# A change to a kernel

A Trainium2 kernel in raw Bass. Each change is traced through the code before it is run; then its result is given, and at the end why.

## The inputs

From the reference program:

~~~python
D_MODEL = 1024
BATCH = 1
SEQ = 2048
DEPTH = 1
DEC_BATCH = 8
DEC_SEQ = 8
PAST_LEN = 4096
PAGE_SIZE = 128
SSM_WIDTH = D_MODEL // 2
SSM_GROUP = 16
N_SSM_GROUPS = SSM_WIDTH // SSM_GROUP
SSM_STATE = 64
ATTN_WIDTH = D_MODEL - SSM_WIDTH
HEAD_DIM = 64
N_HEADS = ATTN_WIDTH // HEAD_DIM
N_KV_HEADS = 2
GQA = N_HEADS // N_KV_HEADS
KV_WIDTH = N_KV_HEADS * HEAD_DIM
IN_WIDTH = SSM_WIDTH + ATTN_WIDTH + 2 * KV_WIDTH
WINDOW = 128
BLOCK = 128
NUM_BUCKETS = 32
MAX_DISTANCE = 128
N_EXPERT_GROUPS = 4
EXPERTS_PER_GROUP = 4
N_EXPERTS = N_EXPERT_GROUPS * EXPERTS_PER_GROUP
TOP_K = 2
D_EXPERT = 256
N_MOD = 6
EPS = 1e-6
NEG_INF = -1e30
kernel_name = "hymba_s5_swa_sink_hmoe_decode_step"
~~~

The reference program's inputs, by name, type and shape:

~~~text
x_prompt: float32 [1, 2048, 1024]
x_sample: float32 [8, 8, 1024]
cache_k: float32 [1, 8, 128, 2, 64]
cache_v: float32 [1, 8, 128, 2, 64]
state_ssm_re: float32 [1, 8, 32, 64]
state_ssm_im: float32 [1, 8, 32, 64]
c_prompt: float32 [1, 1024]
c_sample: float32 [8, 1024]
rel_bias_table: float32 [32, 8]
w_ada: float32 [1, 1024, 6144]
b_ada: float32 [1, 6144]
g_pre_mix: float32 [1, 1024]
g_post_mix: float32 [1, 1024]
g_pre_ffn: float32 [1, 1024]
g_post_ffn: float32 [1, 1024]
w_in: float32 [1, 1024, 1280]
ssm_lam_re: float32 [1, 32, 64]
ssm_lam_im: float32 [1, 32, 64]
ssm_log_dt: float32 [1, 32]
ssm_b_re: float32 [1, 32, 64, 16]
ssm_b_im: float32 [1, 32, 64, 16]
ssm_c_re: float32 [1, 32, 16, 64]
ssm_c_im: float32 [1, 32, 16, 64]
ssm_d: float32 [1, 512]
w_glu: float32 [1, 512, 512]
b_glu: float32 [1, 512]
attn_sinks: float32 [1, 8]
g_ssm_out: float32 [1, 512]
g_attn_out: float32 [1, 512]
w_out: float32 [1, 1024, 1024]
w_group_router: float32 [1, 1024, 4]
b_group_router: float32 [1, 4]
w_expert_router: float32 [1, 1024, 4, 4]
b_expert_router: float32 [1, 4, 4]
w_exp_gate: float32 [1, 16, 1024, 256]
w_exp_up: float32 [1, 16, 1024, 256]
w_exp_down: float32 [1, 16, 256, 1024]
~~~

## The kernel

This version passes the check below. Parts that the changes do not touch are left out, as marked.

~~~python
import math
from contextlib import ExitStack
import numpy as np
import concourse.bass as bass
from concourse import mybir
F32 = mybir.dt.float32
F32R = mybir.dt.float32r
BF16 = mybir.dt.bfloat16
I32 = mybir.dt.int32
U32 = mybir.dt.uint32
ALU = mybir.AluOpType
ACT = mybir.ActivationFunctionType
AX = mybir.AxisListType
P = 128
D = 1024
# ... lines 16 to 20 left out
NT = NPT + 1
# ... lines 22 to 33 left out
NE, EPG, NEG_ = 16, 4, 4
# ... lines 35 to 66 left out
class Routing:
# ... lines 68 to 70 left out
        self.wgu, self.wd, self.o = own("wgu", 0, [P, 12 * D]), own("wd", 12, [P, 6 * D]), own("o", 18, [P, 2, D])
# ... lines 72 to 75 left out
    def constants(self, s):
        self.first_gu = [s.sem(f"first_gu{e}") for e in range(NSL)]
        self.x2_stored, self.hn_stored = s.sem("x2_stored"), s.sem("hn_stored")
        self.rc, self.before = (s.stack.enter_context(s.nc.sbuf_tensor(f"route_{n}", [P, w], F32, side="right")) for n, w in (("rc", RCW), ("before", P)))
    def load_first(self, sp, T, experts):
        slots = self.wgu[:, :].rearrange("p (s k f) -> p s k f", s=NSL, k=KD)
        for e in experts:
            for half, name in enumerate(("w_exp_gate", "w_exp_up")):
                view = T[name].rearrange("a e (p k) f -> p (a e) k f", p=P)
                sp.dma_start(slots[:, e, :, half * DE:(half + 1) * DE], view[:, e, :, :]).then_inc(self.first_gu[e], 16)
class Steps:
    def __init__(self, eng, sem):
        self.eng, self.sem, self.base, self.n = eng, sem, 0, 0
    def then(self, ins):
        ins.then_inc(self.sem, 1)
        self.n += 1
        self.eng.wait_ge(self.sem, self.base + self.n)
    def mark(self, ins):
        ins.then_inc(self.sem, 1)
        self.n += 1
# ... lines 96 to 124 left out
def front(nc, T, top, cT):
    with Stage(nc, top, "fr") as s:
# ... lines 127 to 175 left out
        stored = [s.sem("st_even"), s.sem("st_odd")]
# ... lines 177 to 179 left out
        reduced, sins, step, pstep, e_ready, singles = (s.sem(n) for n in ("reduced", "sins", "step", "pstep", "e_ready", "singles"))
# ... lines 181 to 276 left out
        def _(pool):
# ... lines 278 to 302 left out
            for c in range(NCK):
# ... lines 304 to 312 left out
                nc.gpsimd.tensor_tensor(R(b, "MS").rearrange("p g (t c) -> p g t c", t=L), a, d, ALU.subtract).then_inc(tab_p, 1)
# ... lines 314 to 356 left out
            def out(t):
                act.wait_ge(rstd_ready, t + 2 if t else 1)
                if t:
                    act.wait_ge(stored[(t + 1) % 2], (t + 1) // 2 * 16)
                for c, (c0, n) in enumerate(cols):
                    act.wait_ge(mm_done, t * 3 + c + 1)
                    A(proj[:, (t + 1) % 2, c0:c0 + n], ps_m[:, c, 0:n], ACT.Copy, scale=st[:, (t + 1 if t else 0) % 4, 3:4]).then_inc(out_a, 1)
# ... lines 364 to 420 left out
        def _(pe):
# ... lines 422 to 459 left out
            def product(t):
                pe.wait_ge(moved_v, t * 2 + 2)
                for c, (c0, n) in enumerate(cols):
# ... lines 463 to 467 left out
                    if t == 1 and c == 0:
                        pe.wait_ge(s_out, SAMPLE_OUT)
                        for b, (b0, n) in enumerate(cols):
                            nc.tensor.matmul(ps_x[:, b, 0:n], ident[0:SR, NS:NS + 1].broadcast_to([SR, P]), proj[0:SR, 0, b0:b0 + n], start=True, stop=True).then_inc(s_mm, 1)
# ... lines 472 to 537 left out
        def _(dve):
# ... lines 539 to 543 left out
            def tt(out, a, b, op):
                then(vec.tensor_tensor(out, a, b, op))
            def stt(out, a, c, b, o1, o2):
                then(vec.scalar_tensor_tensor(out, a, c, b, o1, o2))
            def low(k):
                dve.wait_ge(rounded, k + 1)
                vec.scalar_tensor_tensor(wlo[:, k, :], raw[k], gcol[:, k:k + 1], whi[:, k, :].bitcast(F32), ALU.mult, ALU.subtract).then_inc(rest, 1)
# ... lines 551 to 569 left out
            def move(t):
                for h in range(2):
                    part = slice(4 * h, 4 * h + 4)
                    dve.wait_ge(moved_a, t * 2 + h + 1)
                    vec.tensor_tensor(lo[:, t % 2, part, :], ps_t[:, h, :].rearrange("p (k n) -> p k n", k=4),
                                      hi[:, t % 2, part, :].bitcast(F32), ALU.subtract).then_inc(moved_v, 1)
# ... lines 576 to 618 left out
            def angles():
# ... lines 620 to 632 left out
                dve.sem_inc(prepared, 1)
# ... lines 634 to 650 left out
                dve.sem_inc(reduced, 1)
# ... lines 652 to 677 left out
            def inputs():
# ... lines 679 to 703 left out
                dve.sem_inc(singles, 1)
            def turns(levels):
# ... lines 706 to 725 left out
                if levels[-1] == 8:
                    ts(ES[:, :, :, :], Ea[:, :, NG:, :], sgn[:, 0:1], None, ALU.mult, ALU.bypass)
                    dve.sem_inc(e_ready, 1)
# ... lines 729 to 734 left out
            def tables(c):
# ... lines 736 to 753 left out
                dve.sem_inc(mats, 1)
# ... lines 755 to 760 left out
                vec.tensor_tensor(R(b, "COS").rearrange("p g (a b) -> p g a b", a=16), x_, y_, ALU.subtract).then_inc(tab_v, 1)
# ... lines 762 to 813 left out
    half = NBUCKET // 2
# ... lines 815 to 822 left out
class AttentionBias:
# ... lines 824 to 835 left out
    def negate(self, nc, dve):
        dve.wait_ge(self.loaded, 32)
        dve.wait_ge(self.masked, 1)
        nc.vector.tensor_scalar(self.neg[:, :, :], self.tab[:, :].unsqueeze(1).broadcast_to([NBUCKET + 1, COPIES, NH]), -1.0, None, ALU.mult).then_inc(self.negated, 1)
# ... lines 840 to 902 left out
def s5(nc, T, top, cT, first, proj_stored):
    with Stage(nc, top, "s5") as s:
# ... lines 905 to 1012 left out
            def out(g):
                act.wait_ge(y_done, g + 1)
                if g >= 2:
                    act.wait_ge(y_flipped, g - 1)
                C(yT[:, g % 2, :], ps_v[:, 0:NCH + DB], ACT.Copy).then_inc(yT_ready, 1)
# ... lines 1018 to 1128 left out
        def _(dve):
# ... lines 1130 to 1141 left out
            def scan(g):
# ... lines 1143 to 1156 left out
                vec.tensor_tensor_scan(G[:, par, :], r8[:, g:g + 1].broadcast_to([P, NCH]), w1[:, par, :], 0.0, ALU.mult, ALU.add).then_inc(g_ready, 1)
# ... lines 1158 to 1263 left out
def attention(nc, T, top, mw, first, early, staging):
# ... lines 1265 to 1267 left out
    with Stage(nc, top, "at") as s:
# ... lines 1269 to 1284 left out
        (in_even, in_odd, sunk, q_flipped, k_flipped, q_moved, k_moved, summed, o_moved, scored, biased, shifted, exped, es_ready, turned, pt_a, pt_v,
         attended, den, rden, o_out, st_even, st_odd) = (s.sem(n) for n in (
# ... lines 1287 to 1422 left out
        def _(dve):
# ... lines 1424 to 1470 left out
            def out(p):
                dve.wait_ge(rden, p + 1)
                dve.wait_ge(attended, p + 1)
                if ORDER[p] == "S":
                    for half, bank in enumerate((ps_o, ps_q)):
                        c = slice(half * NKV, (half + 1) * NKV)
                        last = vec.tensor_tensor(s_o[:, c, :, :].rearrange("p k b d -> p k (b d)"), bank[:, :].rearrange("p (k m) -> p k m", k=NKV),
                                                 rd[:, p % 2, c].unsqueeze(2).broadcast_to([P, NKV, 4 * HD]), ALU.mult)
                    last.then_inc(o_out, 1)
                else:
                    t = ORDER[p]
                    if t >= 2:
                        dve.wait_ge(tile_out[t % 2], t // 2 * 16)
                    vec.tensor_tensor(o[:, t % 2, :].rearrange("p (k g d) -> p k g d", k=NKV, g=GQ), ps_o[:, :].rearrange("p (g k d) -> p k g d", g=GQ, k=NKV),
                                      rd[:, p % 2, :].rearrange("p (k g) -> p k g", k=NKV).unsqueeze(3).broadcast_to([P, NKV, GQ, HD]), ALU.mult).then_inc(o_out, 1)
# ... lines 1486 to 1645 left out
def mixing(nc, T, top, m, lg, plan, ident):
    with Stage(nc, top, "mx") as s:
# ... lines 1648 to 1658 left out
        half = s.sb("half", [P, 2])
# ... lines 1660 to 1663 left out
        S = {n: s.sem(n) for n in names}
        blk = s.block()
        HALF = NPT // 2
        LAST = NT - 1
# ... lines 1668 to 1673 left out
        def run(eng, step, pairs=HALF - 1):
# ... lines 1675 to 1688 left out
        def _(sp):
# ... lines 1690 to 1713 left out
            def step(before2, before, tile, after, after2):
                if after2:
                    load_ya(after2)
                if before:
                    store(before)
                    clear(before.t)
                    if after:
                        load_x(after)
            for n in ("stx_even", "stx_odd", "sth_even", "sth_odd"):
                sp.sem_inc(S[n], 16)
            for n in ("in_even", "in_odd"):
                sp.sem_inc(S[n], 32)
# ... lines 1726 to 1749 left out
        def _(pool):
            nc.gpsimd.memset(half[:, :], -0.5).then_inc(S["halved"], 1)
            pool.wait_ge(S["halved"], 1)
            def power(u, src, col, n, scales, part, ready):
                pool.wait_ge(S[src], u.t + 1)
                pool.sem_inc(S["passed"], 1)
# ... lines 1756 to 1766 left out
            def step(before2, before, tile, after, after2):
                if before:
                    norms_out(before)
                if after:
                    norms_in(after)
# ... lines 1772 to 1775 left out
        def _(act):
# ... lines 1777 to 1811 left out
            def step(before2, before, tile, after, after2):
                if before:
                    square_mix(before)
                if after:
                    square_attn(after)
                if after2:
                    gelu_square(after2)
                if before:
                    square_x2(before)
                if after:
                    glu(after, after2)
                else:
                    square_mix(tile)
                if before:
                    move(before, hnT, "n_flipped", "n_moved_a")
                if after2:
                    round_z(after2)
                if before:
                    parts(before)
                if after:
                    round_h(after)
            for n in ("sq_ready", "th1_ready"):
                act.sem_inc(S[n], 2)
# ... lines 1835 to 1842 left out
            end = Tile(0, LAST)
            act.dma_start(x2v[:, LAST:LAST + 1, :], x[:, end.par, :].unsqueeze(1)).then_inc(plan.x2_stored, 16)
            act.wait_ge(S["hn_ready"], NT)
            act.dma_start(hnv[:, LAST:LAST + 1, :], hn[:, end.par, :].unsqueeze(1)).then_inc(plan.hn_stored, 16)
# ... lines 1847 to 1850 left out
        def _(dve):
# ... lines 1852 to 1860 left out
            def move_z(u, hi=zT[:, :, :], lo=z_lo[:, :, :]):
                dve.wait_ge(S["z_hi"], u.t + 1)
                vec.tensor_tensor(lo, ps_z[:, :].rearrange("p (k n) -> p k n", k=4), hi.bitcast(F32), ALU.subtract).then_inc(S["z_moved"], 1)
            def move_h(u):
                for h in range(2):
                    part = slice(4 * h, 4 * h + 4)
                    dve.wait_ge(S["h_moved_a"], u.t * 2 + h + 1)
                    vec.tensor_tensor(h_lo[:, part, :], ps_t[:, h, :].rearrange("p (k n) -> p k n", k=4), hT[:, part, :].bitcast(F32),
                                      ALU.subtract).then_inc(S["h_moved_v"], 1)
# ... lines 1870 to 1909 left out
            def step(before2, before, tile, after, after2):
                if before:
                    residual(before)
                if after:
                    glu(after, after2)
                if before:
                    modulated(before)
                if after2:
                    gelu_product(after2)
                if after:
                    norms(after)
                if before2:
                    logits(before2)
                if before:
                    move(before, hnT, "n_flipped", "n_moved_v")
                if after2:
                    move_z(after2)
                if after:
                    move_h(after)
            for n, k in (("z_ready", 1), ("glu_used", 1), ("mix_used", 2), ("lg_used", 1), ("g_step", 2), ("w_ready", 2)):
                dve.sem_inc(S[n], k)
# ... lines 1931 to 1952 left out
        def _(pe):
# ... lines 1954 to 2005 left out
            def step(before2, before, tile, after, after2):
                if after and before:
                    glu(after, before2)
                mix(tile, 0)
                if before2:
                    fold(before2, after)
                mix(tile, 1)
                if before:
                    flip_n(before)
                if after2:
                    flip_z(after2)
                if before:
                    route(before)
                if after:
                    flip_h(after)
# ... lines 2021 to 2026 left out
            end = Tile(0, LAST)
            for h in range(2):
                pe.wait_ge(S["hn_ready"], LAST + 1) if h else pe.wait_ge(S["hn_first"], 1)
                for k in range(4):
                    last = nc.tensor.transpose(ps_t[:, h, k * P:(k + 1) * P], hn[:, end.par, (4 * h + k) * P:(4 * h + k + 1) * P], ident[:, :])
                last.then_inc(S["n_flipped" if h else "n_first"], 1)
            fold(Tile(0, LAST - 1))
            route(Tile(0, LAST))
# ... lines 2035 to 2049 stand in the diff
PW = KD * 2 * DE // PARTS
MAGIC_R = 12582912.0
RC = {}
_at = 0
for _n, _w in (("iota", P), ("tile", 2 * NT), ("order", 4), ("keep", NE * NT), ("q", 1), ("valid", NT), ("dump", 2 * NT), ("tau", NTILE), ("least", NE), ("half_tile", NHALF), ("half", NHALF), ("place", NTILE), ("nowhere", 1)):
    RC[_n] = (_at, _w)
    _at += _w
RCW = _at
def routing_constants():
# ... lines 2059 to 2065 stand in the diff
    dump[NS:, :, NT - 1] = NSLOT
    parts["valid"], parts["dump"] = valid, dump.reshape(P, -1)
    return np.concatenate([parts[n] for n in RC], 1).astype(np.float32)
def moe(nc, T, top, lg, plan_in):
    E16 = [P, NT, NE]
    with Stage(nc, top, "ex") as s:
        rc, before = plan_in.rc, plan_in.before
# ... lines 2073 to 2084 left out
        nt, end, begin = s.sb("nt", [P, NE]), s.sb("end", [P, NE]), s.sb("begin", [P, NE])
# ... lines 2086 to 2092 left out
        used, odd, odd_end, odd_at, end_row, top_row = (s.sb(n, [P, NE]) for n in ("used", "odd", "odd_end", "odd_at", "end_row", "top_row"))
        ones16 = s.sb("ones16", [P, NE])
        wgu, wd = plan_in.wgu, plan_in.wd
# ... lines 2096 to 2102 left out
        Tq = x_bf[:, 2 * NT * P:2 * NT * (P + 2 * NTILE)].rearrange("p (t a n) -> p t a n", a=2, n=NTILE)
# ... lines 2104 to 2112 left out
        cmp = gates[0:1, 0:NWHOLE * NE].rearrange("p (t e) -> p t e", e=NE)
        o, free = plan_in.o, s.sb("free", [16, 4])
# ... lines 2115 to 2131 stand in the diff
                 "sg_ready a_ready a_flipped a_moved d_done o_out_a st_even st_odd").split()
        S = {n: s.sem(n) for n in names}
        ps_r, ps_c, ps_i = ps_o[:, 0:NT * NE], ps_o[:, 512:512 + NT * NE], ps_a[:, 0:2 * NTILE]
        C = {n: rc[:, a:a + w] for n, (a, w) in RC.items()}
        half = lambda n: slice(0, NT) if n == 0 else slice(NT, 2 * NT)
        blk = s.block()
        for n in range(U):
            for name in ("gu", "d", "x"):
# ... lines 2140 to 2145 left out
        for e in range(NSL):
            S["first_gu", e], S["first_d", e] = plan_in.first_gu[e], s.sem(f"first_d{e}")
        for n in range(NT):
# ... lines 2149 to 2155 stand in the diff
        yv = T["o_y_prompt"].rearrange("a (n p) d -> p (a n) d", p=P)
        rows_of = lambda t: slice(0, NS) if t == LAST else slice(0, P)
        sem = lambda name, par: S[f"{name}_{'odd' if par else 'even'}"]
        gv, uv = (T[n].rearrange("a e (p k) f -> p (a e) k f", p=P) for n in ("w_exp_gate", "w_exp_up"))
        dv = T["w_exp_down"].rearrange("a e (k p) n -> p (a e) k n", p=P)
        gu_slots = wgu[:, :].rearrange("p (s k f) -> p s k f", s=NSL, k=KD)
        d_slots = wd[:, :].rearrange("p (s k f) -> p s k f", s=NSL, k=2)
        spare = lambda a, n: a[:, 4 * n:4 * n + 4, :].rearrange("p a d -> p (a d)").rearrange("p (k f) -> p k f", k=KD)
        gu_rooms = [[gu_slots[:, 0, :, :]] + [spare(a, n) for n in range(2) for a in (spare_hi, spare_lo)], [gu_slots[:, n, :, :] for n in (1, 2)]]
        d_rooms = [[d_slots[:, 0, :, :]] + [a[:, :, :] for a in wd_spare], [d_slots[:, n, :, :] for n in (1, 2)]]
        gu_of, d_of = lambda step, side: gu_rooms[side][step % GU_RING[side]], lambda step, side: d_rooms[side][step % D_RING[side]]
# ... lines 2167 to 2175 stand in the diff
            plan_in.load_first(sp, T, range(NSL - 1, NSL))
            sp.wait_ge(plan_in.hn_stored, 16)
            sp.dma_start(w5_rest[:, :, :], w_row5[:, 6:8, :]).then_inc(S["w5_in"], 16)
            sp.wait_ge(S["mm5"], 1)
            for e in range(NSL):
                sp.dma_start(d_slots[:, e, :, :], dv[:, e, :, :]).then_inc(S["first_d", e], 16)
# ... lines 2182 to 2186 left out
            def expert(t):
                e = sp.value_load(plan[0:1, 0, bass.ds(t, 1)], min_val=0, max_val=NE - 1)
                fresh = sp.value_load(plan[0:1, 1, bass.ds(t, 1)], min_val=0, max_val=1)
                return e, fresh, sp.value_load(plan[0:1, 2, bass.ds(t, 1)], min_val=0, max_val=NSL - 1)
            def gate_up_weights(t, n):
                e, fresh, slot = expert(t)
                sp.wait_ge(S["w_split"], t * PARTS + PARTS)
                for half, view in enumerate((gv, uv)):
                    sp.dma_start(gu_slots[:, bass.ds(slot, 1), :, half * DE:(half + 1) * DE], view[:, bass.ds(e, 1), :, :], cond=fresh).then_inc(S["gu", n], 16)
            def down_weights(t, n):
# ... lines 2197 to 2207 stand in the diff
                for n in range(U):
                    gate_up_weights(i * U + n + AHEAD, (n + AHEAD) % U)
                    down_weights(i * U + n, n)
            def load_x2(t):
                R = rows_of(t)
                sp.dma_start(x2_of(t)[R, :], T["x2"][t * P:t * P + R.stop, :]).then_inc(S["x2", t], 16)
            def half_expert(step, side, always):
                h = step + side * NPAIR
                e = sp.value_load(plan_h[0:1, 0, h:h + 1], min_val=0, max_val=NE - 1)
                return e, {} if always else {"cond": sp.value_load(plan_h[0:1, 1, h:h + 1], min_val=0, max_val=1)}
            def half_gate_up(step, side):
                ring = GU_RING[side]
                e, there = half_expert(step, side, side == 0 and 1 <= step < ring)
                if step >= ring:
                    sp.wait_ge(S["gu_done"], NWHOLE + step - ring + 1)
                elif side or step == 0:
                    sp.wait_ge(S["w_split"], (NWHOLE + NSL) * PARTS)
                else:
                    sp.wait_ge(S["gu_done"], NWHOLE - 1 if step < 3 else NWHOLE)
                for half, view in enumerate((gv, uv)):
                    sp.dma_start(gu_of(step, side)[:, :, half * DE:(half + 1) * DE].unsqueeze(1), view[:, bass.ds(e, 1), :, :], **there).then_inc(S["half_gu", side, step % ring], 16)
            def half_down(step, side):
                ring = D_RING[side]
                e, there = half_expert(step, side, side == 0 and 1 <= step < ring)
                if step >= ring:
                    sp.wait_ge(S["d_done"], NSL + NWHOLE + step - ring + 1)
                elif side or step == 0:
                    sp.wait_ge(S["d_split"], 2 * NWHOLE)
                else:
                    sp.wait_ge(S["d_done"], NSL + NWHOLE)
                sp.dma_start(d_of(step, side).unsqueeze(1), dv[:, bass.ds(e, 1), :, :], **there).then_inc(S["half_d", side, step % ring], 16)
            def load_x2_past(step, tiles):
# ... lines 2240 to 2250 stand in the diff
            half_gate_up(1, 1)
            half_gate_up(1, 0)
# ... lines 2253 to 2258 left out
            for step in range(NPAIR):
                if step == 0:
                    half_down(1, 0)
                    half_down(2, 0)
# ... lines 2263 to 2276 stand in the diff
            def load_f(t):
                R = rows_of(t)
                sp.dma_start(f_of(t)[R, :], T["acc"][t * P:t * P + R.stop, :]).then_inc(S["f", t], 16)
# ... lines 2280 to 2287 stand in the diff
                    for b in range(DB):
                        sp.dma_start(G2[b * DT:(b + 1) * DT, 1, :], mod_row(T, 5, 1 + b, DT)).then_inc(S["G2_samples"], 16)
            sp.wait_ge(S["y_out"], NT * 16)
        @blk.gpsimd
        def _(pool):
            pool.dma_start(free[0:16, 0:2], T["rconst"][0:16, 0:2]).then_inc(S["st_even"], 16)
            pool.dma_start(free[0:16, 2:4], T["rconst"][0:16, 2:4]).then_inc(S["st_odd"], 16)
# ... lines 2295 to 2303 left out
            chain = Steps(pool, S["weighed"])
# ... lines 2305 to 2326 left out
            for t in range(NTILE):
                if t + 2 < NTILE:
                    weigh(t + 2)
# ... lines 2330 to 2337 stand in the diff
                nc.gpsimd.tensor_tensor(f_of(t), f_of(t), x2_of(t), ALU.add).then_inc(S["y_pool"], 1)
        @blk.scalar
        def _(act):
            act.sem_inc(S["o_out_a"], 2)
# ... lines 2342 to 2350 left out
            def round_w(t, par, parts, slot):
                for c in parts:
                    A(w_hi[:, par, c * PW:(c + 1) * PW], wgu[:, bass.ds(slot * (KD * 2 * DE) + c * PW, PW)], ACT.Copy).then_inc(S["w_rounded"], 1)
            def weights_of(t, n, q):
                act.wait_ge(S["gu", n], q * 32 + 32)
# ... lines 2356 to 2362 left out
            def round_d(t, n, q, slot):
                act.wait_ge(S["d", n], q * 16 + 16)
                for k in range(2):
                    A(wd_hi[:, k, :], wd[:, bass.ds(slot * (2 * D) + k * D, D)], ACT.Copy).then_inc(S["d_rounded"], 1)
            def slot_of(t):
                return act.value_load(plan[0:1, 2, bass.ds(t, 1)], min_val=0, max_val=NSL - 1)
            def out(t, par, q):
                act.wait_ge(S["d_done"], t + NSL + 1)
                act.wait_ge(sem("st", par), q * 16 + 16)
                for c in range(2):
                    A(o[:, par, c * 512:(c + 1) * 512], ps_o[:, c * 512:(c + 1) * 512], ACT.Copy).then_inc(S["o_out_a"], 1)
            act.wait_ge(S["first_gu", 0], 32)
# ... lines 2375 to 2378 left out
            for n in range(2):
# ... lines 2380 to 2384 left out
                A(Tq[:, half(n), 0, :], hits[n], ACT.Copy, scale=C["q"]).then_inc(S["numbered"], 1)
            move_x(0, 0)
            act.wait_ge(S["planned"], 1)
            for e in range(1, NSL):
                act.wait_ge(S["first_gu", e], 32)
# ... lines 2390 to 2396 left out
            for e in range(NSL):
                act.wait_ge(S["first_d", e], 16)
            round_d(0, 0, 0, 0)
            move_a(0)
            def step(t, k, i, more=True):
                par = k % 2
                gate(t, par)
                if more:
                    move_x(t + 2, par)
                    slot = weights_of(t + 2, (k + 2) % U, i + (k + 2) // U)
                    round_w(t + 2, par, range(PARTS // 2), slot)
                out(t - 1, 1 - par, i * (U // 2) + (k - 1) // 2)
                move_a(t)
                round_d(t, k % U, i + k // U, slot_of(t))
                if more:
                    round_w(t + 2, par, range(PARTS // 2, PARTS), slot)
# ... lines 2413 to 2419 stand in the diff
                    A(xT_whole[t % 2][:, 4 * h:4 * h + 4, :], ps_t[:, h, :].rearrange("p (k n) -> p k n", k=4), ACT.Copy).then_inc(S["x_moved_a"], 1)
            for t in range(NWHOLE - 2, NTILE):
                gate(t, t % 2)
                if t + 2 < NTILE:
                    move_x_whole(t + 2)
                out(t - 1, (t - 1) % 2, (t - 1) // 2)
                if t < NWHOLE:
                    move_a(t)
                    round_d(t, t % U, t // U, slot_of(t))
# ... lines 2429 to 2435 stand in the diff
            act.wait_ge(S["x_moved_a"], 2 * NTILE)
            act.wait_ge(S["G2_in"], 16)
            A(ps_gain, G2[:, 0, :], ACT.Copy).then_inc(S["gain_moved"], 1)
            def root(t):
                R = rows_of(t)
                act.wait_ge(S["f", t], 16)
                A(junk[R, :], f_of(t)[R, :], ACT.Square, accum_out=norm[R, t, 0:1]).then_inc(S["summed"], 1)
                act.wait_ge(S["summed"], t + 1)
                A(norm[R, t, 1:2], norm[R, t, 0:1], ACT.Sqrt, scale=1.0 / D, bias=eps[R, :]).then_inc(S["rooted"], 1)
            def store_y(t):
# ... lines 2446 to 2450 left out
                act.dma_start(dst, f_of(t)[rows_of(t), :]).then_inc(S["y_out"], 16)
# ... lines 2452 to 2458 left out
        def _(dve):
            vec = nc.vector
            dve.sem_inc(S["w_split"], NSL * PARTS)
            chain = Steps(dve, S["step"])
# ... lines 2463 to 2480 left out
            vec.tensor_tensor(ex[:, :, :], gl, over4(mg), ALU.subtract).then_inc(S["de"], 1)
# ... lines 2482 to 2488 left out
            vec.tensor_tensor(e2, m2, m1, ALU.subtract).then_inc(S["de"], 1)
# ... lines 2490 to 2498 left out
            chain.then(vec.reciprocal(gp, gp))
            ts(den, e2, 1.0, None, ALU.add, ALU.bypass)
            chain.then(vec.reciprocal(den, den))
# ... lines 2502 to 2504 left out
            counts = prod[:, 1, :, :].rearrange("p t e -> p (t e)").rearrange("p (e t) -> p e t", e=NE)
            chain.then(vec.tensor_copy(counts, ps_c.rearrange("p (t e) -> p e t", t=NT)))
            chain.then(vec.tensor_tensor_scan(sumt[:, :, :].rearrange("p e t -> p (e t)"), C["keep"], counts.rearrange("p e t -> p (e t)"), 0.0, ALU.mult, ALU.add))
            ts(nt[:, :], sumt[:, :, NT - 1], 1.0 / P, (HROWS - 1.0) / P - 0.5 + 0.5 / P, ALU.mult, ALU.add)
# ... lines 2509 to 2515 stand in the diff
            chain.mark(vec.tensor_scalar(odd[:, :], odd[:, :], 0.5, None, ALU.is_ge))
            chain.mark(vec.tensor_scalar(end_row[:, :], end[:, :], float(P), None, ALU.mult))
            chain.then(vec.tensor_scalar(top_row[:, :], end[:, NE - 1:NE].broadcast_to([P, NE]), float(P), float(SPLIT_AT), ALU.mult, ALU.max))
            chain.then(vec.tensor_tensor_scan(odd_end[:, :], ones16[:, :], odd[:, :], 0.0, ALU.mult, ALU.add))
            chain.mark(vec.tensor_tensor(top_row[:, :], top_row[:, :], end_row[:, :], ALU.subtract))
            tt(odd_at[:, :], odd_end[:, :], odd[:, :], ALU.subtract)
            chain.mark(vec.scalar_tensor_tensor(odd_at[:, :], odd_at[:, :], float(HROWS), top_row[:, :], ALU.mult, ALU.add))
            tt(sumt[:, :, :], sumt[:, :, :], counts, ALU.subtract)
            tt(sumt[:, :, :], sumt[:, :, :], begin[:, :].unsqueeze(2).broadcast_to([P, NE, NT]), ALU.add)
            tt(slot[:, :, :], sumt[:, :, :].rearrange("p e t -> p t e"), ps_r.rearrange("p (t e) -> p t e", t=NT), ALU.add)
            beyond, by_tile = prod[:, 0, :, :], lambda a: a[:, :].unsqueeze(1).broadcast_to([P, NT, NE])
            tt(beyond, slot[:, :, :], by_tile(end_row), ALU.is_ge)
# ... lines 2528 to 2538 left out
            dve.sem_inc(S["tailed"], 1)
# ... lines 2540 to 2545 left out
            for n in range(2):
                vec.tensor_tensor(hits[n], st_[:, half(n)].unsqueeze(2).broadcast_to(wide_t), C["tau"].unsqueeze(1).broadcast_to(wide_t), ALU.is_equal).then_inc(S["hit"], 1)
            dve.wait_ge(plan_in.x2_stored, 16)
            dve.wait_ge(S["hit"], 2)
            vec.tensor_tensor(Tq[:, half(1), 1, :], hits[1], C["tile"][:, half(1)].unsqueeze(2).broadcast_to(wide_t), ALU.mult).then_inc(S["tiled_late"], 1)
            for n in range(2):
                vec.tensor_tensor(Pm[:, half(n), :], sp_[:, half(n)].unsqueeze(2).broadcast_to(wide_p), C["iota"].unsqueeze(1).broadcast_to(wide_p), ALU.is_equal).then_inc(S["matched"], 1)
            def split_w(t, par, parts, slot):
                for c in parts:
                    dve.wait_ge(S["w_rounded"], t * PARTS + c + 1)
                    vec.tensor_tensor(w_lo[:, par, c * PW:(c + 1) * PW], wgu[:, bass.ds(slot * (KD * 2 * DE) + c * PW, PW)],
                                      w_hi[:, par, c * PW:(c + 1) * PW].bitcast(F32), ALU.subtract).then_inc(S["w_split"], 1)
            split_w(0, 0, range(1), 0)
            dve.wait_ge(S["turned"], 1)
            chain.then(vec.tensor_copy(rowf[:, :], ps_i[:, NTILE:]))
            chain.then(vec.scalar_tensor_tensor(rowf[:, :], rowf[:, :], float(P), ps_i[:, 0:NTILE], ALU.mult, ALU.add))
            vec.tensor_scalar(rows[:, :], rowf[:, :], -1.0, 0.0, ALU.add, ALU.max).then_inc(S["rows_ready"], 1)
            by_expert = lambda a: a[0:1, :].unsqueeze(1)
            tt(cmp[:, :, :], C["tau"][0:1, 0:NWHOLE].unsqueeze(2).broadcast_to([1, NWHOLE, NE]), by_expert(end).broadcast_to([1, NWHOLE, NE]), ALU.is_ge)
            ts(none[:, :], rowf[:, :], 0.0, None, ALU.is_equal, ALU.bypass)
            chain.then(vec.scalar_tensor_tensor(none[:, :], none[:, :], C["nowhere"], rowf[:, :], ALU.mult, ALU.add))
            vec.tensor_scalar(to[:, :], none[:, :], -1.0, None, ALU.add).then_inc(S["to_ready"], 1)
# ... lines 2568 to 2578 stand in the diff
            chain.then(vec.scalar_tensor_tensor(slot_w, slot_w, -float(NSL), order, ALU.mult, ALU.add))
            vec.tensor_copy(plan[:, :, :], et[:, 0:3, :]).then_inc(S["planned"], 1)
            dve.wait_ge(S["planned"], 1)
            def move_x(t, par):
                for h in range(2):
                    part = slice(4 * h, 4 * h + 4)
                    dve.wait_ge(S["x_moved_a"], t * 2 + h + 1)
                    vec.tensor_tensor(x_lo[par][:, part, :], ps_t[:, h, :].rearrange("p (k n) -> p k n", k=4), xT[par][:, part, :].bitcast(F32),
                                      ALU.subtract).then_inc(S["x_moved_v"], 1)
            def split_d(t, slot):
                dve.wait_ge(S["a_moved"], t + 1)
                vec.scalar_tensor_tensor(a_lo[:, :, :], ps_a[:, 0:2 * P].rearrange("p (k n) -> p k n", k=2), 0.5, a_hi[:, :, :].bitcast(F32), ALU.mult, ALU.subtract).then_inc(S["a_split"], 1)
                for k in range(2):
                    dve.wait_ge(S["d_rounded"], t * 2 + k + 1)
                    vec.tensor_tensor(wd_lo[:, k, :], wd[:, bass.ds(slot * (2 * D) + k * D, D)], wd_hi[:, k, :].bitcast(F32), ALU.subtract).then_inc(S["d_split"], 1)
# ... lines 2594 to 2603 left out
                tt(cmp_h[:, 0, :, :], C["half_tile"][0:1, :].unsqueeze(2).broadcast_to(wide_h), by_expert(end).broadcast_to(wide_h), ALU.is_ge)
# ... lines 2605 to 2637 left out
            def step(t, k, i, more=True):
                par = k % 2
                own = slot_of(t)
                gate(t, k % U)
                if more:
                    move_x(t + 2, par)
                    slot = slot_of(t + 2)
                    split_w(t + 2, par, range(PARTS // 2), slot)
                split_d(t, own)
                if more:
                    split_w(t + 2, par, range(PARTS // 2, PARTS), slot)
# ... lines 2649 to 2656 stand in the diff
                R = rows_of(t)
                dve.wait_ge(S["rooted"], t + 1)
# ... lines 2659 to 2661 left out
                if t in BY_POOL:
                    vec.scalar_tensor_tensor(f_of(t), f_of(t), norm[R, t, 2:3], gain, ALU.mult, ALU.mult).then_inc(S["gained"], 1)
                    return
                vec.scalar_tensor_tensor(ps_f[R, :], f_of(t)[R, :], norm[R, t, 2:3], gain, ALU.mult, ALU.mult).then_inc(S["g_ready"], 1)
# ... lines 2666 to 2668 left out
                vec.tensor_tensor(f_of(t)[R, :], ps_f[R, :], x2_of(t)[R, :], ALU.add).then_inc(S["y_ready"], 1)
# ... lines 2670 to 2675 left out
        def _(pe):
            pe.sem_inc(S["d_done"], NSL)
# ... lines 2678 to 2694 left out
            def flip_x(t, n, q, first=False):
                pe.wait_ge(S["x", n], q * 16 + 16)
                if not first:
                    pe.wait_ge(S["x_moved_v"], t * 2)
                for k in range(KD):
                    last = nc.tensor.transpose(ps_t[:, k // 4, k % 4 * P:(k % 4 + 1) * P], x_columns(n, k), ident[:, :])
                last.then_inc(S["x_flipped"], 1)
            def gate_up(t, n):
                pe.wait_ge(S["x_moved_v"], t * 2 + 2)
                pe.wait_ge(S["w_split"], (t + NSL + 1) * PARTS)
# ... lines 2705 to 2721 left out
                        last = three_products(nc, ps_o[:, at], a_hi[:, k, :], a_lo[:, k, :], wd_hi[:, k, at], wd_lo[:, k, at], k == 0, k == 1)
                last.then_inc(S["d_done"], 1)
# ... lines 2724 to 2731 stand in the diff
            flip_x(0, 0, 0, True)
            flip_x(1, 1, 0)
            gate_up(0, 0)
            flip_x(2, 2, 0)
            flip_a(0)
            pe.wait_ge(S["mod5"], 1)
            with pe.Fori(0, NWHOLE // U - 1) as i:
                steps(i * U, i, U)
            def flip_x_whole(t):
                pe.wait_ge(S["x", t % U], (t // U + 1) * 16)
                pe.wait_ge(*((S["x_moved_v"], t * 2) if t == NWHOLE else (S["x_moved_a"], t * 2)))
# ... lines 2743 to 2745 left out
            def gate_up_halves(t):
# ... lines 2747 to 2750 left out
                for k in range(KD):
                    for side in range(2):
                        rows = slice(side * HROWS, (side + 1) * HROWS)
                        last = nc.tensor.matmul(ps_h[rows, t % 2, :], xT_whole[t % 2][:, k, rows], gu_of(step, side)[:, k, :], start=(k == 0), stop=(k == KD - 1))
                last.then_inc(S["gu_done"], 1)
            def down_halves(t):
                pe.wait_ge(S["a_moved"], t + 1)
                step = t - NWHOLE
                for side, ring in enumerate(D_RING):
                    pe.wait_ge(S["half_d", side, step % ring], (step // ring + 1) * 16)
                for c in range(2):
                    at = slice(c * 512, (c + 1) * 512)
                    pe.wait_ge(S["o_out_a"], t * 2 + c + 1)
                    for k in range(2):
                        for side in range(2):
# ... lines 2766 to 2772 stand in the diff
                else:
                    gate_up_halves(t)
                if t + 2 < NTILE:
                    flip_x_whole(t + 2)
                if t <= NWHOLE:
# ... lines 2778 to 2781 left out
            down_halves(NTILE - 1)
def constants():
    q = np.arange(P)
# ... lines 2785 to 2841 left out
~~~

## The check

Each version is built for the chip and then run in the instruction-level simulator with its race detector on. The run must end, and the outputs must be finite and agree with the reference within bounds. A version can fail by a data race, a semaphore race, a deadlock, NaN or inf, wrong values, a read of memory that it has not written, or a refusal by the build. The simulator fills memory that was never written with NaN and refuses most reads of bytes that still belong to an earlier tile.

## Change 1, to the kernel above

~~~diff
--- before.py
+++ after.py
@@ -2035,15 +2035,16 @@
             fold(Tile(0, LAST))
 PAIRS = 2 * (SEQ + NS)
 HROWS = P // 2
-NWHOLE, NPAIR = 32, 10
+NWHOLE, NPAIR = 33, 8
 NHALF, SPLIT_AT = 2 * NPAIR, NWHOLE * P
 NTILE = NWHOLE + NPAIR
 NSLOT = NTILE * P
 NSL = 3
 U = 4
+NLOOP = (NWHOLE // U - 1) * U
 NKEPT = 0
 GU_RING, D_RING = (5, 2), (3, 2)
-assert max(2 * z + (PAIRS + (HROWS - 1) * (NE - z)) // HROWS for z in range(NSL + 1)) - 2 * NWHOLE <= NHALF and NE <= NHALF
+assert max(2 * z + (PAIRS + (HROWS - 1) * (NE - z)) // HROWS for z in range(2)) - 2 * NWHOLE <= NHALF and NE <= NHALF
 LAG = 3
 AHEAD = 2
 PARTS = 4
@@ -2059,7 +2060,7 @@
     q = np.arange(P)
     parts = {"iota": np.tile(np.arange(P), (P, 1)), "tile": np.tile(np.arange(NT), (P, 2)), "order": np.tile([8, 4, 2, 1], (P, 1)),
              "keep": np.tile((np.arange(NT) > 0).astype(int), (P, NE)), "q": q[:, None] + 1, "nowhere": q[:, None] + TOK + 1, "place": np.arange(NTILE) * P + q[:, None], "tau": np.tile(np.arange(NTILE), (P, 1)),
-             "least": np.tile(np.arange(NE) < NSL, (P, 1)), "half_tile": np.tile(NWHOLE + np.arange(NHALF) // 2, (P, 1)), "half": np.tile(np.arange(NHALF), (P, 1))}
+             "least": np.tile(np.arange(NE) < 1, (P, 1)), "half_tile": np.tile(NWHOLE + np.arange(NHALF) // 2, (P, 1)), "half": np.tile(np.arange(NHALF), (P, 1))}
     valid = np.ones((P, NT))
     valid[NS:, NT - 1] = 0
     dump = np.zeros((P, 2, NT))
@@ -2115,17 +2116,17 @@
         o_all, TE = o[:, :, :].rearrange("p n d -> p (n d)"), NT * NE
         OH, prod = (o_all[:, n * 2 * TE:(n + 1) * 2 * TE].rearrange("p (k t e) -> p k t e", k=2, e=NE) for n in range(2))
         cmp_h = o_all[0:1, 0:2 * NHALF * NE].rearrange("p (a h e) -> p a h e", a=2, e=NE)
-        hits = [o_all[:, a:a + NT * NTILE // 2].bitcast(BF16).rearrange("p (t n) -> p t n", n=NTILE) for a in (6 * TE, 2 * TE)]
+        hits = [o_all[:, a:a + (NT * NTILE + 1) // 2].bitcast(BF16)[:, 0:NT * NTILE].rearrange("p (t n) -> p t n", n=NTILE) for a in (6 * TE, 2 * TE)]
         sumt, slot = o_all[:, 4 * TE:5 * TE].rearrange("p (e t) -> p e t", t=NT), o_all[:, 5 * TE:6 * TE].rearrange("p (t e) -> p t e", e=NE)
         ps_t, ps_h, ps_a, ps_o = s.ps("ps_t", [P, 2, 512]), s.ps("ps_h", [P, 2, 512]), s.ps("ps_a", [P, 512]), s.ps("ps_o", [P, D])
         G2 = wd[:, 4 * D:6 * D].rearrange("p (n d) -> p n d", d=D)
         spare_hi, spare_lo = (nc.alloc_sbuf_tensor_at(f"ex_spare{n}", [P, 8, D], F32, offset=at) for n, at in enumerate((at_hi, at_lo)))
         x2_first, row5 = own("x2_first", at_x_lo, [P, D]), own("row5", at_row5, [P, 768])
-        x2_of = lambda t: x2_first[:, :] if t < 1 else wgu[:, (t - 1) * D:t * D] if t < 5 else spare_hi[:, t - 5, :] if t < 9 else spare_lo[:, t - 9, :] if t < 13 else wgu[:, (t - 9) * D:(t - 8) * D]
+        x2_of = lambda t: x2_first[:, :] if t < 1 else spare_hi[:, t + 3, :] if t < 5 else spare_lo[:, t - 1, :] if t < 9 else wgu[:, (t - 9) * D:(t - 8) * D]
         w5 = lambda k: wd[:, k * D:(k + 1) * D] if k < 6 else w5_rest[:, k - 6, :]
         bias5, gain5, c5 = row5[:, 0:256], row5[:, 256:512], row5[:, 512:768].rearrange("p (k n) -> p k n", k=KD)
         norm, eps = s.sb("norm", [P, NT, 3]), s.sb("eps", [P, 1])
-        f_of = lambda t: spare_hi[:, t + 4, :] if t < 4 else spare_lo[:, t, :] if t < 8 else wgu[:, t * D:(t + 1) * D] if t < 12 else x[:, t - 12, 0:D] if t < 16 else wd[:, 2 * D:3 * D]
+        f_of = lambda t: spare_hi[:, t, :] if t < 4 else spare_lo[:, t - 4, :] if t < 8 else wgu[:, t * D:(t + 1) * D] if t < 12 else x[:, t - 12, 0:D] if t < 16 else wd[:, 2 * D:3 * D]
         ps_gain, ps_f = (a[:, :, :].rearrange("p n d -> p (n d)") for a in (ps_t, ps_h))
         junk = wd[:, 3 * D:4 * D]
         names = ("halved G2_in G2_samples eps_set warm tailed hit tiled tiled_late numbered tail_out weighed wt_ready to_ready summed rooted rstd gained gain_moved y_pool g_ready y_ready y_out cleared5 consts5 w5_in mm5 mod5 row5 out5 ident_in step de exped hot counted planned matched turned rows_ready x_flipped x_moved_a x_moved_v w_rounded w_split d_rounded d_split a_split gu_done th_ready "
@@ -2149,7 +2150,7 @@
             S["f", n] = s.sem(f"f{n}")
         for t in range(NKEPT, NT):
             S["x2", t] = s.sem(f"x2_{t}")
-        HT = NTILE // 2
+        EVEN, ODD = (NTILE + 1) // 2, NTILE // 2
         LAST = NT - 1
         BY_POOL = [t for t in range(NKEPT, LAST) if t % 3]
         BY_DVE = [t for t in range(NT) if t not in BY_POOL]
@@ -2167,9 +2168,8 @@
         @blk.sync
         def _(sp):
             w_row5 = T["w_ada"][0, :, 5 * D:6 * D].rearrange("(k p) n -> p k n", p=P)
-            for n in range(NSL):
-                sp.sem_inc(S["gu", n], 32)
-                sp.sem_inc(S["d", n], 16)
+            sp.sem_inc(S["gu", 0], 32)
+            sp.sem_inc(S["d", 0], 16)
             sp.dma_start(ident[:, :], T["ident"]).then_inc(S["ident_in"], 16)
             sp.dma_start(wd[:, :].rearrange("p (k n) -> p k n", n=D), w_row5[:, 0:6, :]).then_inc(S["w5_in"], 16)
             sp.dma_start(c5, T["cT"].rearrange("p (k n) -> p k n", k=KD)).then_inc(S["w5_in"], 16)
@@ -2197,11 +2197,14 @@
                 e, fresh, slot = expert(t)
                 sp.wait_ge(S["d_done"], t + 1)
                 sp.dma_start(d_slots[:, bass.ds(slot, 1), :, :], dv[:, bass.ds(e, 1), :, :], cond=fresh).then_inc(S["d", n], 16)
-            for t in range(U):
-                if t + AHEAD >= NSL:
-                    gate_up_weights(t + AHEAD, (t + AHEAD) % U)
-                if t >= NSL:
-                    down_weights(t, t)
+            for t in range(1, NSL):
+                sp.wait_ge(S["first_gu", t], 32)
+                gate_up_weights(t, t)
+            for t in range(1, U):
+                gate_up_weights(t + AHEAD, (t + AHEAD) % U)
+                if t < NSL:
+                    sp.wait_ge(S["first_d", t], 16)
+                down_weights(t, t)
                 if t == 1:
                     store_row5()
             with sp.Fori(1, NWHOLE // U - 1) as i:
@@ -2240,11 +2243,10 @@
                 sp.wait_ge(S["gu_done"], NWHOLE + step + 1)
                 for t in tiles:
                     load_x2(t)
-            for n in range(U):
-                t = NWHOLE - U + n
+            for t in range(NLOOP, NWHOLE):
                 if t + AHEAD < NWHOLE:
-                    gate_up_weights(t + AHEAD, (n + AHEAD) % U)
-                down_weights(t, n)
+                    gate_up_weights(t + AHEAD, (t + AHEAD) % U)
+                down_weights(t, t % U)
             sp.wait_ge(S["halved"], 1)
             half_gate_up(0, 0)
             half_gate_up(0, 1)
@@ -2263,14 +2265,14 @@
                 for side in (1, 0):
                     if step + GU_RING[side] < NPAIR:
                         half_gate_up(step + GU_RING[side], side)
-                if step == 5:
-                    load_x2_past(5, range(0, 5))
+                if step == 3:
+                    load_x2_past(3, range(0, 5))
+                elif step == 4:
+                    load_x2_past(4, range(5, 9))
+                elif step == 5:
+                    load_x2_past(5, range(9, 13))
                 elif step == 6:
-                    load_x2_past(6, range(5, 9))
-                elif step == 7:
-                    load_x2_past(7, range(9, 13))
-                elif step == 8:
-                    load_x2_past(8, range(13, NT))
+                    load_x2_past(6, range(13, NT))
                 for side in (1, 0):
                     if step + D_RING[side] < NPAIR:
                         half_down(step + D_RING[side], side)
@@ -2280,8 +2282,8 @@
             sp.wait_ge(S["d_done"], NSL + NTILE)
             sp.wait_ge(S["out5"], 4 * 16)
             sp.dma_start(G2[:, 0, :], mod_row(T, 5)).then_inc(S["G2_in"], 16)
-            sp.wait_ge(S["st_even"], (HT + 1) * 16)
-            sp.wait_ge(S["st_odd"], (HT + 1) * 16)
+            sp.wait_ge(S["st_even"], (EVEN + 1) * 16)
+            sp.wait_ge(S["st_odd"], (ODD + 1) * 16)
             for t in range(NT):
                 load_f(t)
                 if t == 8:
@@ -2330,8 +2332,8 @@
                 if t + 2 < NTILE - U:
                     refill(t + 2)
                 store(t)
-            pool.wait_ge(S["st_even"], (HT + 1) * 16)
-            pool.wait_ge(S["st_odd"], (HT + 1) * 16)
+            pool.wait_ge(S["st_even"], (EVEN + 1) * 16)
+            pool.wait_ge(S["st_odd"], (ODD + 1) * 16)
             for n, t in enumerate(BY_POOL):
                 pool.wait_ge(S["x2", t], 16)
                 pool.wait_ge(S["gained"], n + 1)
@@ -2413,7 +2415,8 @@
             with act.Fori(0, NWHOLE // U - 1) as i:
                 for k in range(1, U + 1):
                     step(i * U + k, k, i)
-            step(NWHOLE - U + 1, 1, NWHOLE // U - 1)
+            for t in range(NLOOP + 1, NWHOLE - 2):
+                step(t, t - NLOOP, NLOOP // U)
             def move_x_whole(t):
                 act.wait_ge(S["x_flipped"], t + 1)
                 for h in range(2):
@@ -2429,7 +2432,7 @@
                 else:
                     act.wait_ge(S["a_flipped"], t + 1)
                     A(aT[:, :, :], ps_a[:, 0:2 * P].rearrange("p (k n) -> p k n", k=2), ACT.Copy, scale=0.5).then_inc(S["a_moved"], 1)
-            out(NTILE - 1, 1, HT - 1)
+            out(NTILE - 1, (NTILE - 1) % 2, (NTILE - 1) // 2)
             act.wait_ge(S["eps_set"], 1)
             A(norm[:, 0, 1:2], eps[:, :], ACT.Sqrt).then_inc(S["warm"], 1)
             act.wait_ge(S["warm"], 1)
@@ -2509,7 +2512,6 @@
             ts(nt[:, :], nt[:, :], MAGIC_R, None, ALU.add, ALU.bypass)
             chain.then(vec.scalar_tensor_tensor(nt[:, :], nt[:, :], -MAGIC_R, C["least"], ALU.add, ALU.max))
             chain.mark(vec.scalar_tensor_tensor(odd[:, :], nt[:, :], -float(P), sumt[:, :, NT - 1], ALU.mult, ALU.add))
-            chain.mark(vec.tensor_scalar(used[:, :], nt[:, :], 0.5, None, ALU.is_ge))
             chain.then(vec.tensor_tensor_scan(end[:, :], ones16[:, :], nt[:, :], 0.0, ALU.mult, ALU.add))
             tt(begin[:, :], end[:, :], nt[:, :], ALU.subtract)
             ts(begin[:, :], begin[:, :], float(P), None, ALU.mult, ALU.bypass)
@@ -2568,11 +2570,15 @@
             expert, fresh, slot_w, order = (et[:, n, :] for n in range(4))
             red(expert, cmp[:, :, :], ALU.add)
             ts(expert, expert, NE - 1.0, None, ALU.min, ALU.bypass)
+            tt(used[0:1, :], end[0:1, :], end[0:1, NE - 1:NE].broadcast_to([1, NE]), ALU.is_lt)
+            chain.then(vec.scalar_tensor_tensor(used[0:1, :], nt[0:1, :], 0.5, used[0:1, :], ALU.is_ge, ALU.mult))
             tt(cmp[:, :, :], cmp[:, :, :], by_expert(used).broadcast_to([1, NWHOLE, NE]), ALU.mult)
             red(order, cmp[:, :, :], ALU.add)
             chain.mark(vec.memset(fresh[:, 0:1], 0.0))
+            tt(slot_w, expert, order, ALU.subtract)
             tt(fresh[:, 1:], order[:, 1:], order[:, 0:NWHOLE - 1], ALU.not_equal)
-            chain.mark(vec.scalar_tensor_tensor(fresh, order, NSL - 0.5, fresh, ALU.is_gt, ALU.mult))
+            chain.then(vec.scalar_tensor_tensor(slot_w, order, 1.0 - NSL, slot_w, ALU.add, ALU.max))
+            chain.then(vec.scalar_tensor_tensor(fresh, slot_w, 0.5, fresh, ALU.is_gt, ALU.mult))
             ts(slot_w, order, 1.0 / NSL, 0.5 / NSL - 0.5, ALU.mult, ALU.add)
             ts(slot_w, slot_w, MAGIC_R, None, ALU.add, ALU.bypass)
             ts(slot_w, slot_w, -MAGIC_R, None, ALU.add, ALU.bypass)
@@ -2649,8 +2655,8 @@
             with dve.Fori(0, NWHOLE // U - 1) as i:
                 for k in range(1, U + 1):
                     step(i * U + k, k, i)
-            for k in range(1, U):
-                step(NWHOLE - U + k, k, NWHOLE // U - 1, k == 1)
+            for t in range(NLOOP + 1, NWHOLE):
+                step(t, t - NLOOP, NLOOP // U, t + 2 < NWHOLE)
             for t in range(NWHOLE, NTILE):
                 gate(t, t % U)
             def finish(t):
@@ -2724,8 +2730,7 @@
             def steps(t0, i, n):
                 for k in range(1, n + 1):
                     gate_up(t0 + k, k % U)
-                    if n == U or k == 1:
-                        flip_x(t0 + k + 2, (k + 2) % U, i + (k + 2) // U)
+                    flip_x(t0 + k + 2, (k + 2) % U, i + (k + 2) // U)
                     down(t0 + k - 1)
                     flip_a(t0 + k)
             pe.wait_ge(S["ident_in"], 16)
@@ -2766,7 +2771,7 @@
                             rows = slice(side * HROWS, (side + 1) * HROWS)
                             last = nc.tensor.matmul(ps_o[rows, at], aT[:, k, rows], d_of(step, side)[:, k, at], start=(k == 0), stop=(k == 1))
                 last.then_inc(S["d_done"], 1)
-            steps(NWHOLE - U, NWHOLE // U - 1, 1)
+            steps(NLOOP, NLOOP // U, NWHOLE - 3 - NLOOP)
             for t in range(NWHOLE - 2, NTILE):
                 if t < NWHOLE:
                     gate_up(t, t % U)
~~~

### Trace

1. The hunks in order.
- NWHOLE goes 32→33, NPAIR 10→8, NTILE 42→41, NHALF 20→16; NLOOP = 28 is added. The capacity assert now covers z in range(2).
- "least" keeps only expert 0 at one tile or more.
- `hits` is rounded up for an odd element count. `x2_of` and `f_of` are remapped over the spares and wgu.
- HT becomes EVEN = 21, ODD = 20.
- sync: only gu0 and d0 are pre-incremented. Tiles 1 and 2 get conditional loads. The tail runs 28..32, and the x2 loads move to steps 3..6.
- sync, pool and scalar: the final st waits and the last `out` change.
- vector: `used` is computed late on partition 0, and `fresh` gets a new rule.
- scalar, vector and tensor: the peeled whole-tile steps follow NLOOP.

2. Capacity. PAIRS = 2*(2048+64) = 4224. For z=0: 5232//64 = 81, and 81-66 = 15. For z=1: 2 + 5169//64 = 82, and 82-66 = 16. Both are ≤ NHALF = 16, and NE = 16 ≤ 16. Only one expert is forced by "least", so z stops at 1.

3. `hits`: NT*NTILE = 697, so 349 fp32 words. The two ranges are 1632..1981 and 544..893. The first ends below 2048 and the second below 4*TE = 1088. The slice to 697 bf16 elements factors as 17*41. `cmp_h` needs 512 words of `o_all`.

4. `cmp` needs 33*16 = 528 words of `gates`, up from 512. The allocation of `gates` is left out, so this stays undecided.

5. Is `fresh` right? `used` is 1 for experts with nt ≥ 0.5 and end below the total, so order rises by one per expert change and stays flat past the last tile. slot_w = max(order-2, expert-order) exceeds 0.5 when order ≥ 3 or when the preload at slot `order` belongs to another expert. Expert 0 always owns tile 0, so fresh[0] = 0 is right. `tt` and `chain.then` wait between dependent lines. `used` is written on row 0 before `by_expert(used)` reads that row. The lines 2528-2538 are left out, so another reader there cannot be excluded or assumed.

6. Can the new loads of tiles 1 and 2 collide with the preloads? `sp.wait_ge(S["first_gu", t], 32)` precedes each, and `first_d` precedes each down load. A fresh tile 2 with order 1 uses slot 1, whose preload was awaited at t=1. Tile 3 may use slot 0, and its `w_split` wait of 16 means 12 initial plus tile 0's 4. The down load of tile 3 waits d_done ≥ 4, which is tile 0 done. These close.

7. Semaphore totals on the whole tiles. The sync loop ends with gate-up loads through 29; the tail adds 30, 31, 32. gu0 then carries tiles 0,4,...,32, nine loads. Scalar `step(30, 2, 7)` calls `weights_of(32, 0, 8)`, which waits 288 = 9*32. `round_d(32, 0, 8, ...)` waits 144 = 9*16 on d0. Both are reachable.

8. PE: `steps(28, 7, 2)` runs gate_up 29 and 30 and flips x 31 and 32, the latter waiting x0 at 9*16. The loop then takes 31 onward and `flip_x_whole(33)` waits x_moved_v ≥ 66. The vector engine moves x for 0..32, giving 66. It splits w to 12+132 = 144 = (33+3)*4, and d to 66 = 2*NWHOLE. No deadlock appears here.

9. Output buffers. `out(40, 0, 20)` waits st_even ≥ 336: the initial 16 plus the 20 even stores 0..38. Final totals are 22*16 and 21*16, equal to EVEN+1 and ODD+1.

10. The late x2 loads. The side-0 gate-up ring is slot 0, hi0, lo0, hi1, lo1. hi1 is last used by step 3, lo1 by step 4, slot 0 by step 5, and slot 1 (side 1) by step 6. `load_x2_past` at 3, 4, 5, 6 waits gu_done ≥ NWHOLE+step+1, and its tiles 1-4, 5-8, 9-12 and 13-16 map to exactly these rooms.

11. When are the side-0 rooms filled first? Unchanged line: `sp.wait_ge(S["gu_done"], NWHOLE - 1 if step < 3 else NWHOLE)`. Steps 1 and 2 target `spare(spare_hi, 0)` and `spare(spare_lo, 0)`, rows 0..3, 4096 words each. That is the size of one parity of w_hi or w_lo (PARTS*PW = 4096). The definitions of `at_hi` and `at_lo` are left out. Still, the wait pattern (one tile less for the n=0 pair, all tiles for the n=1 pair) has meaning only if the n=0 rooms are parity 0 of the split weights and n=1 parity 1.

12. With NWHOLE = 32, the last whole tile was 31, parity 1. gu_done ≥ 31 means tiles 0..30 finished gate_up, so parity 0, last used by 30, was free. With NWHOLE = 33, the last whole tile is 32. `step(30, 2, 7)` has par = 0 and calls `round_w(t + 2, par, ...)` and `split_w(t + 2, par, ...)`, so tile 32 occupies parity 0. The wait becomes gu_done ≥ 32, meaning tiles 0..31 only.

13. Does another wait on sync cover tile 32? Before `half_gate_up(1, 0)` come `half_gate_up(0, ...)`, waiting w_split ≥ 144, and `down_weights(32, 0)`, waiting d_done ≥ 33, which is down of tile 29. w_split 144 orders the DMA after the vector writes of w_lo but also is the very value on which PE starts `gate_up(32)`. `S["halved"]` is a planning signal from its name; its incrementing line is left out. `half_gate_up(1, 1)` again waits only w_split. Nothing printed waits gu_done ≥ 33.

14. The load of step 1 side 0 is unconditional (`always` is true for 1 <= step < 5). It therefore writes hi0 while the matmuls of tile 32 may still be reading w_hi parity 0, and step 2 does the same for w_lo. DMA and PE are ordered only by semaphores; the Trainium skill's big-picture page calls unsynchronised concurrent access to the same memory a real hazard.

15. Remaining: `xT_whole[t % 2]` for tile 33 is parity 1, and tile 31, gated just before, is parity 1 too. `f_of` for 0..7 uses the hi0 and lo0 rooms after all downs. Both hold.

16. Weighing. The missing order between the DMA into the parity-0 split weights and `gate_up(32)` exists on every schedule, since gu_done = 32 and w_split = 144 both precede that gate_up. If the bytes were overwritten early, wrong values would follow, but the race detector should report first. The size of `gates` is the main rival, as a build refusal. The forecast is a data race.

Verdict before the run: it fails with a data race (chance of passing: 8 in 100).

### Result

The version failed with a data race.

~~~text
RaceCondition: Single-core race (core 0)
WRITE(ex_spare0_9329) without proper synchronization with prior op READ(ex_w_hi) which is PE instruction #5623, but this WRITE is only synchronized with PE instructions through #5589. The current op is SDMA packets on HWDGE queue of SP (qSPDynamicHW) engines 0,1,2,3,4,5,6,7,8,9,10,11,12,13,14,15 (#475 on engine 0).
Prior Instruction I-14941 :  PE Matmult out=[dt.float32@ex_ps_h_set:[[1024, 128], [1, 512]]] in=[dt.float32r@ex_w_hi_set+1536:[[8192, 128], [1, 512]], dt.float32r@ex_x_lo_even_set+384:[[1024, 128], [1, 128]]] start_tensor_calc=False stop_tensor_calc=False tile_size=(128, 128) tile_position=(0, 0) 
Current Instruction I-10754 :  SP DMACopy out=[dt.float32@ex_spare0_9329_set:[[8192, 128], [512, 8], [1, 256]], R64[SP_bcreg0_lo:SP_bcreg0_hi]] in=[dt.float32@in_w_exp_gate_dram_set:R[SP_tmp_10752][[256, 1024], [1, 1], [1, 256]], R64[SP_bcreg0_lo:SP_bcreg0_hi]] queue=qSPDynamicHW mode=Copy oob_is_err=True cce_op=AluOpType.bypass single_packet=False ant_dge_precooked=False  update:S[ex_half_gu01]+=16
~~~

## Trying a fix

Steps 11 to 14 found it. In the message `ex_spare0` is room hi0, written by `half_gate_up(1, 0)`; the read of `ex_w_hi+1536` lies in parity 0, used by `gate_up(32)`. PE is ordered only through #5589, short of #5623, because `NWHOLE - 1` counts tiles 0 to 31. The same mend covers step 2 and lo0.

~~~diff
--- before.py
+++ after.py
@@ -2227,5 +2227,5 @@
                     sp.wait_ge(S["w_split"], (NWHOLE + NSL) * PARTS)
                 else:
-                    sp.wait_ge(S["gu_done"], NWHOLE - 1 if step < 3 else NWHOLE)
+                    sp.wait_ge(S["gu_done"], NWHOLE)
                 for half, view in enumerate((gv, uv)):
                     sp.dma_start(gu_of(step, side)[:, :, half * DE:(half + 1) * DE].unsqueeze(1), view[:, bass.ds(e, 1), :, :], **there).then_inc(S["half_gu", side, step % ring], 16)
~~~

Count 33 on `gu_done` is reached only when `gate_up(32)` has finished, so both parities of the split weights are free for steps 1 to 4. That product needs only whole-tile loads, which sync issues earlier, so no cycle of waits appears. The down rooms already wait for every whole tile. What remains is a fault hidden behind this race, in left-out waits for the odd tile count or in the new plan values; a pass is likely. Chance of passing: 78 in 100.

The patched version passed the check.

The run confirms that the race is gone and that no second fault shows in the simulator; the patched version was not run on a chip.

The patch cures the fault: `gu_done` ≥ 33 follows the last read of both parities. The overlap of the step 1 and step 2 fills with `gate_up(32)` that it removes was the fault itself. Reordering `gu_rooms` would not be enough alone: with the parity-1 rooms first, steps 6 and 7 would fill them again, so `x2_of` and `f_of`, or else the `load_x2_past` steps, would have to move as well.

"Needs only whole-tile loads, which sync issues earlier" is too narrow: `flip_x` waits `S["x", n]`, likely raised by pool's left-out `refill`.

## Why change 1 failed

A room may be filled from sync only after the last earlier access by a compute engine to its bytes, under whatever tensor name, by a wait or a barrier that orders the load after that access.

With 32 whole tiles, `NWHOLE - 1` covered tile 30, the last user of parity 0, and that protected these fills.

A chip could be harmed: the Trainium skill's big-picture page calls unsynchronised access to the same memory a real hazard. Corruption was not run.

The trace in hindsight. Steps 11 to 14 decided it, with the right room, parity and wait.

Step 7 is false in "nine loads": gu0 gets eight loads (tiles 4 to 32) plus the initial `sp.sem_inc(S["gu", 0], 32)`; its total of 288 holds.

Step 11 inferred the overlay from the wait pattern because `at_hi` and `at_lo` are left out; the message confirms it for `w_hi`. The same race on `w_lo` at step 2 is likely, and no run showed it alone.

Step 4's doubt about `gates` and step 5's about other readers of `used` stood on left-out lines. The patched version keeps both changes, so neither fails the check.

To carry over. When a tile count changes parity, recompute which double-buffer half the last tile uses, and check every reuse of those bytes whose wait is derived from the count, such as the count or the count minus one.
